# A change to a kernel

A Trainium2 kernel in Tile. Each change is traced through the code before it is run; then its result is given, and at the end why.

## The inputs

From the reference program:

~~~python
D_MODEL = 1024
BATCH = 1
SEQ = 2048
DEPTH = 1
MIX_WIDTH = 2 * D_MODEL
GDN_WIDTH = MIX_WIDTH // 2
MLSTM_WIDTH = MIX_WIDTH - GDN_WIDTH
GDN_HEADS = 8
GDN_DK = GDN_WIDTH // GDN_HEADS
GDN_DV = GDN_WIDTH // GDN_HEADS
MLSTM_HEADS = 8
MLSTM_DV = MLSTM_WIDTH // MLSTM_HEADS
MLSTM_DQK = MLSTM_DV // 2
CONV_K = 5
CHUNK = 64
RMS_EPS = 1e-6
L2_EPS = 1e-6
GDN_IN_SIZES = (GDN_WIDTH, GDN_WIDTH, GDN_WIDTH, GDN_WIDTH, 2 * GDN_HEADS, 2 * GDN_HEADS)
MLSTM_IN_SIZES = (MLSTM_HEADS * MLSTM_DQK, MLSTM_HEADS * MLSTM_DQK, MLSTM_WIDTH, MLSTM_WIDTH, MLSTM_WIDTH, 4 * MLSTM_HEADS)
GDN_IN = sum(GDN_IN_SIZES)
MLSTM_IN = sum(MLSTM_IN_SIZES)
IN_WIDTH = GDN_IN + MLSTM_IN
kernel_name = 'hybrid_gdn_mlstm_bidir_block'
_drawn_inputs = setup_inputs
def setup_inputs(seed: int = 0) -> dict:
    key = jax.random.key(seed)
    ks = jax.random.split(key, 16)
    f32 = jnp.float32
    x = jax.random.normal(ks[0], (BATCH, SEQ, D_MODEL), f32)
    norm_pre_w = 1.0 + 0.02 * jax.random.normal(ks[1], (DEPTH, D_MODEL), f32)
    w_in = jax.random.normal(ks[2], (DEPTH, D_MODEL, IN_WIDTH), f32) * (D_MODEL ** -0.5)
    gdn_conv_w = jax.random.normal(ks[3], (DEPTH, CONV_K, 3 * GDN_WIDTH), f32) * (CONV_K ** -0.5)
    gdn_a_log = jnp.log(jax.random.uniform(ks[4], (DEPTH, 2, GDN_HEADS), f32, 1.0, 16.0))
    dt = jnp.exp(jax.random.uniform(ks[5], (DEPTH, 2, GDN_HEADS), f32, float(np.log(1e-3)), float(np.log(1e-1))))
    gdn_dt_bias = dt + jnp.log(-jnp.expm1(-dt))
    gdn_norm_w = 1.0 + 0.02 * jax.random.normal(ks[6], (DEPTH, GDN_DV), f32)
    mlstm_conv_w = jax.random.normal(ks[7], (DEPTH, CONV_K, 2 * MLSTM_HEADS * MLSTM_DQK), f32) * (CONV_K ** -0.5)
    i_bias = 0.1 * jax.random.normal(ks[8], (DEPTH, 2, MLSTM_HEADS), f32)
    f_bias = jnp.linspace(3.0, 6.0, MLSTM_HEADS, dtype=f32) + 0.1 * jax.random.normal(ks[9], (DEPTH, 2, MLSTM_HEADS), f32)
    mlstm_gate_bias = jnp.concatenate([i_bias, f_bias], axis=1)
    mlstm_norm_w = 1.0 + 0.02 * jax.random.normal(ks[10], (DEPTH, MLSTM_WIDTH), f32)
    w_out = jax.random.normal(ks[11], (DEPTH, MIX_WIDTH, D_MODEL), f32) * (MIX_WIDTH ** -0.5)
    norm_post_w = 1.0 + 0.02 * jax.random.normal(ks[12], (DEPTH, D_MODEL), f32)
    return {'x': x, 'norm_pre_w': norm_pre_w, 'w_in': w_in, 'gdn_conv_w': gdn_conv_w,
            'gdn_a_log': gdn_a_log, 'gdn_dt_bias': gdn_dt_bias, 'gdn_norm_w': gdn_norm_w,
            'mlstm_conv_w': mlstm_conv_w, 'mlstm_gate_bias': mlstm_gate_bias, 'mlstm_norm_w': mlstm_norm_w,
            'w_out': w_out, 'norm_post_w': norm_post_w}
def setup_inputs(seed=0):
    import zlib
    import numpy as np
    out = dict(_drawn_inputs(seed))
    spreads = {}
    factors = {}
    for name, (base, spread) in spreads.items():
        noise = np.random.default_rng([zlib.crc32(name.encode()), seed]).standard_normal(out[name].shape)
        drawn = base * np.exp(spread * noise) if base else spread * noise
        out[name] = jnp.asarray(drawn.astype(out[name].dtype))
    for name, factor in factors.items():
        out[name] = (out[name] * factor).astype(out[name].dtype)
    return out
~~~

## The kernel

This version passes the check below. Parts that the changes do not touch are left out, as marked.

~~~python
from contextlib import ExitStack
import concourse.bass as bass
import concourse.tile as tile
from concourse import mybir
from concourse.masks import make_identity
from concourse._compat import with_exitstack
F32 = mybir.dt.float32
F32R = mybir.dt.float32r
AF = mybir.ActivationFunctionType
ALU = mybir.AluOpType
PSUM = bass.MemoryType.PSUM
DRAM = bass.MemoryType.DRAM
P = 128
TB = 512
# ... lines 15 to 34 left out
):
    nc = tc.nc
    S, D = x.shape[1], x.shape[2]
    H = D // P
    KC = D // P
    NC = S // P
    NB = S // TB
    CB = TB // P
    U = 2 * H
    GW = H * P
# ... lines 45 to 47 left out
    const = ctx.enter_context(tc.tile_pool(name="const", bufs=1, reuse_waits="tile"))
    cstack = ctx.enter_context(ExitStack())
    cols = cstack.enter_context(tc.tile_pool(name="cols", bufs=1, reuse_waits="tile"))
    dram = ctx.enter_context(tc.tile_pool(name="dram", bufs=1, space=DRAM))
    uq_d = [dram.tile([P, 2, NC, 2, P], F32, name=f"uq_d{h}") for h in range(H)]
    kv_d = [dram.tile([P, NC, 4, P], F32, name=f"kv_d{h}") for h in range(H)]
    ax_d = [dram.tile([P, NC, 96], F32, name=f"ax_d{h}") for h in range(H)]
    zg_d = [dram.tile([P, S], F32, name=f"zg_d{h}") for h in range(2 * H)]
# ... lines 56 to 62 left out
    ident = const.tile([P, P], F32, name="ident")
# ... lines 64 to 68 left out
    npre = const.tile([P, KC], F32, name="npre")
# ... lines 70 to 95 left out
    def flat(t):
        return t.rearrange("p a b -> p (a b)")
    def run(gen):
        for _ in gen:
            pass
    def lead(fill):
        for _ in range(6 * KC):
            next(fill, None)
    def chain(gens):
        for g_ in gens:
            yield from g_
    def weave(side, fill, n_side, n_fill, extra=iter(()), every=1):
        i = 0
        for _ in side:
            i += 1
            for _ in range(n_fill * i // n_side - n_fill * (i - 1) // n_side):
                next(fill, None)
            if i % every == 0:
                next(extra, None)
        run(extra)
    def finish_block(pool, ps, tag, o, so, b, zslot, eps_col, gain):
        rs = pool.tile([P, CB], F32, tag="rs", name="rs")
        if eps_col is None:
            nc.vector.tensor_scalar(
                out=rs, in0=so, scalar1=1.0 / P, scalar2=EPS, op0=ALU.mult, op1=ALU.add
            )
        else:
            nc.vector.scalar_tensor_tensor(
                out=rs, in0=so, scalar=1.0 / P, in1=eps_col, op0=ALU.mult, op1=ALU.add
            )
        nc.gpsimd.tensor_tensor(out=rs, in0=rs, in1=mhalf[:, :CB], op=ALU.pow)
        zt = pool.tile([P, TB], F32, tag="zg", name="zt")
        nc.sync.dma_start(out=zt, in_=zg_d[zslot][:, b * TB : (b + 1) * TB])
        nc.gpsimd.tensor_tensor(
            out=o, in0=o, in1=rs.unsqueeze(2).broadcast_to([P, CB, P]), op=ALU.mult
        )
        def rest():
            pt = ps.tile([P, TB], F32, tag=tag, name="pt")
            for i in range(CB):
                nc.tensor.transpose(pt[:, i * P : (i + 1) * P], o[:, i, :], ident)
            if gain is None:
                nc.vector.tensor_tensor(out=zt, in0=zt, in1=pt, op=ALU.mult)
            else:
                nc.vector.scalar_tensor_tensor(
                    out=zt, in0=pt, scalar=gain, in1=zt, op0=ALU.mult, op1=ALU.mult
                )
            nc.sync.dma_start(
                out=cat_d[:, b * CB : (b + 1) * CB, zslot, :],
                in_=zt.rearrange("p (c i) -> p c i", i=P),
            )
        return rest
    with ExitStack() as p1:
        hpool = p1.enter_context(tc.tile_pool(name="hpool", bufs=1, reuse_waits="tile"))
        wpool = p1.enter_context(tc.tile_pool(name="wpool", bufs=4, reuse_waits="tile"))
        ps_a = p1.enter_context(tc.tile_pool(name="ps_a", bufs=3, space=PSUM, reuse_waits="tile"))
        ps_t = p1.enter_context(tc.tile_pool(name="ps_t", bufs=2, space=PSUM, reuse_waits="tile"))
        hh, hl = [], []
        for b in range(NB):
            hh.append(hpool.tile([P, KC, TB], F32R, name=f"hh{b}"))
            hl.append(hpool.tile([P, KC, TB], F32R, name=f"hl{b}"))
        with tc.tile_pool(name="xp", bufs=2, reuse_waits="tile") as xp:
            for src, n, dst in ((gdn_conv_w, n_gct, gcw), (mlstm_conv_w, n_mct, mcw)):
                raw = xp.tile([5 * n, P], F32, tag="cwr", name="cwr")
                nc.sync.dma_start(out=raw, in_=src[0].rearrange("k (t p) -> (k t) p", p=P))
                pt = ps_t.tile([P, TB], F32, tag="tr", name="pt")
                nc.tensor.transpose(pt[:, : 5 * n], raw, ident[: 5 * n, : 5 * n])
                nc.vector.tensor_copy(out=dst, in_=pt[:, : 5 * n])
            for b in range(NB):
# ... lines 164 to 170 stand in the diff
                    nc.scalar.activation(out=sq, in_=xt, func=AF.Square, accum_out=ss)
                    nc.vector.tensor_scalar(
                        out=ss, in0=ss, scalar1=1.0 / D, scalar2=EPS, op0=ALU.mult, op1=ALU.add
                    )
                    rs = xp.tile([P, 1], F32, tag=f"rs{i}", name="rs")
                    nc.gpsimd.tensor_tensor(out=rs, in0=ss, in1=mhalf[:, 0:1], op=ALU.pow)
                    nc.vector.tensor_scalar(
                        out=xt, in0=xt, scalar1=rs, scalar2=None, op0=ALU.mult
                    )
                    xs.append(xt)
                for k in range(KC):
                    pt = ps_t.tile([P, TB], F32, tag="tr", name="pt")
                    for i in range(CB):
                        nc.tensor.transpose(
                            pt[:, i * P : (i + 1) * P], xs[i][:, k * P : (k + 1) * P], ident
                        )
                    nc.scalar.activation(
                        out=hh[b][:, k, :], in_=pt, func=AF.Copy, scale=npre[:, k : k + 1]
                    )
                    nc.vector.scalar_tensor_tensor(
# ... lines 191 to 200 stand in the diff
            halves = []
            for k0 in range(0, KC, KH):
                wh = wpool.tile([P, KH, P], F32R, tag="wh", name="wh")
                wl = wpool.tile([P, KH, P], F32R, tag="wl", name="wl")
                n = sum(w for _, w in segs)
                for j0 in range(0, KH, KR):
# ... lines 207 to 217 left out
                        o += w
                    js = slice(j0, j0 + KR)
                    nc.scalar.copy(out=wh[:, js], in_=raw)
                    nc.gpsimd.tensor_tensor(
                        out=wl[:, js], in0=raw, in1=wh[:, js].bitcast(F32), op=ALU.subtract
                    )
# ... lines 224 to 231 stand in the diff
        for h in range(H):
            order += [[(M0 + 2 * QW + i * GW + h * P, P)] for i in (1, 2)]
        ready = []
        def take_w(c0):
            while len(ready) < 2 and order:
                segs = order.pop(0)
                ready.append((segs[0][0], load_w(segs)))
            at, w = ready.pop(0)
            assert at == c0
            return w
# ... lines 242 to 247 left out
        def project(w, b):
            ps = ps_a.tile([P, TB], F32, tag="acc", name="acc")
            for k in range(KC):
                wh, wl = w[k // KH]
                for i, (l, r) in enumerate(((wh, hh), (wh, hl), (wl, hh))):
                    nc.tensor.matmul(
                        ps, l[:, k % KH, :], r[b][:, k, :],
                        start=(k == 0 and i == 0), stop=(k == KC - 1 and i == 2),
                    )
                    yield
            flush()
            return ps
        def whole(gen):
            try:
                while True:
                    next(gen)
            except StopIteration as e:
                return e.value
        dstack = p1.enter_context(ExitStack())
        dpool = dstack.enter_context(tc.tile_pool(name="dpool", bufs=1, reuse_waits="tile"))
        gdn = p1.enter_context(ExitStack())
        c1 = gdn.enter_context(tc.tile_pool(name="c1", bufs=1, reuse_waits="tile"))
        nG = c1.tile([P, U, NC], F32, name="nG")
        sc = c1.tile([P, U, NC], F32, name="sc")
        beta = c1.tile([P, U, NC], F32, name="beta")
        ssk = c1.tile([P, H, NC], F32, name="ssk")
# ... lines 274 to 281 stand in the diff
                t = go.tile([P, P], F32, name=name)
                nc.gpsimd.affine_select(
                    out=t, in_=full, compare_op=op, fill=0.0, base=base,
                    pattern=[[pattern, P]], channel_multiplier=cm,
                )
                return t
            tri_f = tri("tri_f", 1, -1)
            tri_b = tri("tri_b", -1, 1)
            anti = tri("anti", 1, 1, base=-(P - 1), op=ALU.is_equal)
            sel_f = tri("sel_f", 0, 1, base=-(P - 1), op=ALU.is_equal)
            sel_b = tri("sel_b", 0, 1, base=0, op=ALU.is_equal)
            iv = go.tile([P, U, NC], F32, name="iv")
            lf = go.tile([P, U, NC], F32, name="lf")
            g = go.tile([P, U, NC], F32, name="g")
            ga = gs.enter_context(tc.tile_pool(name="ga", bufs=1, reuse_waits="tile"))
            grow = ga.tile([NG, S], F32, name="grow")
            gc = ga.tile([P, NG, NC], F32, name="gc")
# ... lines 299 to 305 stand in the diff
                        pt[:, i * NG : (i + 1) * NG], grow[:, c * P : (c + 1) * P], ident[:NG, :NG]
                    )
                nc.vector.tensor_copy(
# ... lines 309 to 314 stand in the diff
            nc.vector.tensor_tensor(out=Y[:, 0:U], in0=gc[:, 0:U], in1=bc(dtb), op=ALU.add)
            nc.vector.tensor_scalar(
                out=Y[:, U : 2 * U], in0=gc[:, U : 2 * U], scalar1=-1.0, scalar2=None, op0=ALU.mult
            )
            nc.vector.tensor_tensor(out=iv, in0=gc[:, 2 * U : 3 * U], in1=bc(mgb[:, 0:U]), op=ALU.add)
            nc.vector.scalar_tensor_tensor(
# ... lines 321 to 323 left out
            Yf = flat(Y)
# ... lines 325 to 331 left out
            nc.vector.tensor_scalar(out=uu, in0=ee, scalar1=1.0, scalar2=None, op0=ALU.add)
            nc.scalar.activation(out=ll, in_=uu, func=AF.Ln)
            nc.vector.scalar_tensor_tensor(
                out=ee, in0=uu, scalar=-1.0, in1=ee, op0=ALU.add, op1=ALU.subtract
# ... lines 336 to 338 left out
            nc.vector.scalar_tensor_tensor(
                out=ll, in0=Yf, scalar=0.0, in1=ll, op0=ALU.max, op1=ALU.add
# ... lines 341 to 345 left out
            nc.vector.tensor_scalar(out=flat(g), in0=flat(g), scalar1=-1.0, scalar2=None, op0=ALU.mult)
            nc.scalar.activation(out=beta, in_=Y[:, U : 2 * U], func=AF.Exp, scale=-1.0)
            nc.vector.tensor_scalar(
                out=lf, in0=Y[:, 2 * U : 3 * U], scalar1=-1.0, scalar2=None, op0=ALU.mult
            )
# ... lines 351 to 357 stand in the diff
                return v
            def to_rows(t, dst):
                f = flat(t)
                n = U * NC
                rt = gp.tile([P, -(-n // P), P], F32, tag="rt", name="rt")
# ... lines 363 to 377 stand in the diff
                out=flat(neG), in0=flat(neG), scalar1=-1.0, scalar2=None, op0=ALU.mult
            )
# ... lines 380 to 395 stand in the diff
                            nc.tensor.matmul(
# ... lines 397 to 426 stand in the diff
            nc.vector.memset(mp, 0.0)
            nc.vector.tensor_copy(out=mp[:, :H, 1:NC], in_=mL[:, :H, 0 : NC - 1])
            nc.vector.tensor_copy(out=mp[:, H:, 0 : NC - 1], in_=mL[:, H:, 1:NC])
            t1 = gp.tile([P, U, NC], F32, name="t1")
# ... lines 431 to 439 stand in the diff
            nc.scalar.activation(out=wkc, in_=wkc, func=AF.Exp)
            nc.vector.tensor_scalar(out=flat(wkc), in0=flat(wkc), scalar1=0.125, scalar2=None, op0=ALU.mult)
            nc.vector.tensor_tensor(out=t2, in0=t2, in1=mp, op=ALU.add)
            nc.scalar.activation(out=dec, in_=t2, func=AF.Exp)
            nc.vector.tensor_scalar(
# ... lines 445 to 451 stand in the diff
            def finish(raw, b):
                acc = place(b)
                nc.scalar.activation(
                    out=acc, in_=raw[:, 0:TB], func=AF.Copy, scale=cw[:, ct : ct + 1]
                )
                for t in range(1, 5):
                    nc.vector.scalar_tensor_tensor(
                        out=acc, in0=raw[:, t : t + TB],
                        scalar=cw[:, t * n_ct + ct : t * n_ct + ct + 1], in1=acc,
                        op0=ALU.mult, op1=ALU.add,
                    )
                nc.scalar.activation(out=acc, in_=acc, func=AF.Silu)
                later.append(lambda: consume(acc, b))
            for b in range(NB):
                ps = yield from project(w, b)
                raw = pool.tile([P, TB + 4], F32, tag="raw", name="raw", bufs=3)
                nc.scalar.copy(out=raw[:, 2 : 2 + TB], in_=ps)
# ... lines 469 to 476 left out
            finish(prev, NB - 1)
        def transposed(src):
            pt = ps_t.tile([P, CB, P], F32, tag="tr", name="pt")
            for j in range(CB):
                nc.tensor.transpose(pt[:, j, :], src[:, j * P : (j + 1) * P], ident)
# ... lines 482 to 488 left out
        def bcol(t, u, cs, w=P):
            return t[:, u, cs].unsqueeze(2).broadcast_to([P, cs.stop - cs.start, w])
        def interleave(parts):
            seqs = [[g_, n, 0] for g_, n in parts]
            total = max(n for _, n in parts)
            for i in range(1, total + 1):
                for s_ in seqs:
                    while s_[2] < s_[1] * i // total:
                        s_[2] += 1
                        if next(s_[0], s_) is s_:
                            s_[2] = 10**9
            for g_, _ in parts[1:]:
                for _ in g_:
                    pass
        def diag_inverse(h):
            hp, PU = 4 * NC, 8 * NC
            L = dpool.tile([P, 32, 32], F32, tag="L", name="L", bufs=1)
            M = dpool.tile([P, 32, 32], F32, tag="M", name="M", bufs=1)
            tmp = dpool.tile([P, 16 * 16], F32, tag="tmp", name="tmp", bufs=1)
# ... lines 508 to 520 left out
            for j in range(31):
                n, m = 31 - j, j + 1
                tv = tmp[:PU, : n * m].rearrange("p (n m) -> p n m", m=m)
                nc.vector.tensor_tensor(
                    out=tv, in0=L[:PU, j, j + 1 : 32].unsqueeze(2).broadcast_to([PU, n, m]),
                    in1=M[:PU, j : j + 1, 0:m].broadcast_to([PU, n, m]), op=ALU.mult,
# ... lines 527 to 531 left out
                if j % 4 == 3:
                    yield
            nc.scalar.copy(out=L[:PU], in_=M[:PU].rearrange("p j i -> p i j"))
            for b in range(4):
# ... lines 536 to 538 left out
                ab = ax_d[h][bs].rearrange("j c i -> c j i")
# ... lines 540 to 550 left out
        ps_k = gps.enter_context(tc.tile_pool(name="ps_k", bufs=3, space=PSUM, reuse_waits="tile"))
        with tc.tile_pool(name="cpool", bufs=2, reuse_waits="tile") as cpool:
            def new_acc(b):
                return cpool.tile([P, TB], F32, tag="acc", name="cacc")
            def gdn_k(h):
                def consume(so, b):
                    cs = slice(b * CB, (b + 1) * CB)
                    nc.sync.dma_start(
                        out=kv_d[h][:, cs, 0, :], in_=so.rearrange("p (c i) -> p c i", i=P)
                    )
                    pt = transposed(so)
                    e = ssk[:, h, cs]
                    sumsq(cpool, pt, e)
                    nc.vector.tensor_scalar(out=e, in0=e, scalar1=EPS, scalar2=None, op0=ALU.add)
# ... lines 565 to 572 left out
                    tk = cpool.tile([P, CB, P], F32, tag="tk", name="tk", bufs=3)
                    nc.scalar.copy(out=tk, in_=pt)
                    nc.sync.dma_start(out=kv_d[h][:, cs, 1, :], in_=tk)
                yield from conv_tile(cpool, GW + h * P, gcw, n_gct, H + h, new_acc, consume)
            def gdn_q(h):
                kqs = {}
                def place(b):
                    kq = cpool.tile([P, 2, TB], F32, tag="kq", name="kq")
# ... lines 581 to 586 left out
                def consume(so, b):
                    kq = kqs.pop(b)
                    cs = slice(b * CB, (b + 1) * CB)
                    nc.sync.dma_start(
                        out=kv_d[h][:, cs, 3, :], in_=so.rearrange("p (c i) -> p c i", i=P)
                    )
                    sq = cpool.tile([P, TB], F32, tag="tk", name="sq", bufs=3)
                    nc.scalar.activation(out=sq, in_=so, func=AF.Square)
                    pt = ps_t.tile([P, CB, P], F32, tag="tr", name="pt")
# ... lines 596 to 599 left out
                    nc.vector.tensor_scalar(
                        out=ssq[:, h, cs], in0=pt[:, 0, :CB], scalar1=EPS, scalar2=EPS * P,
                        op0=ALU.add, op1=ALU.mult,
                    )
                    E = []
                    for d in range(2):
                        u = d * H + h
                        e = cpool.tile([P, CB, P], F32, tag=f"E{d}", name="E")
# ... lines 608 to 611 left out
                        nc.gpsimd.tensor_tensor(out=e, in0=e, in1=bcol(nG, u, cs), op=ALU.add)
                        nc.gpsimd.affine_select(
                            out=e, in_=e, compare_op=ALU.is_ge, fill=NEG, base=0,
# ... lines 615 to 618 left out
                        E.append(e)
                    PB = 2
                    for c0 in range(0, CB, PB):
                        T2 = [
                            cpool.tile([P, PB, 2, P], F32, tag="T2", name="T2", bufs=T2B)
                            for _ in range(2)
                        ]
                        for i in range(PB):
# ... lines 627 to 630 left out
                            for d in range(2):
                                u = d * H + h
                                nc.vector.scalar_tensor_tensor(
                                    out=T2[d][:, i], in0=pk, scalar=sc[:, u, c : c + 1],
                                    in1=E[d][:, c0 + i].unsqueeze(1).broadcast_to([P, 2, P]),
# ... lines 636 to 640 left out
                yield from conv_tile(cpool, h * P, gcw, n_gct, h, place, consume)
            def gdn_v(h):
                def consume(so, b):
                    cs = slice(b * CB, (b + 1) * CB)
                    pt = transposed(so)
                    tk = cpool.tile([P, CB, P], F32, tag="tk", name="tk", bufs=3)
# ... lines 647 to 666 stand in the diff
                run(parts[0][0])
            flush()
        gdn.close()
        def macc(b):
            return mpool.tile([P, TB], F32, tag="acc", name="cacc")
        def m_k(i):
            def consume(so, b):
                cs = slice(b * CB, (b + 1) * CB)
                pt = transposed(so)
                nc.sync.dma_start(
                    out=mkq_d[i].rearrange("j p c s i -> (j p) c s i")[:, cs, 0, :],
                    in_=so.rearrange("p (c i) -> p c i", i=P),
                )
                for j in range(2):
                    h, hs = 2 * i + j, slice(j * 64, (j + 1) * 64)
                    tk = mpool.tile([P, CB, 2, 64], F32, tag="tk", name="tk", bufs=3)
                    for d in range(2):
                        nc.vector.tensor_tensor(
                            out=tk[:, :, d, :], in0=pt[:, :, hs],
                            in1=bcol(wkc, d * H + h, cs, 64), op=ALU.mult,
                        )
                    nc.sync.dma_start(
                        out=mwv_d[h][:, cs, 0:P], in_=tk.rearrange("p c d k -> p c (d k)")
                    )
            yield from conv_tile(mpool, M0 + QW + i * P, mcw, n_mct, H // 2 + i, macc, consume)
        def m_q(i):
            def consume(so, b):
                cs = slice(b * CB, (b + 1) * CB)
                bs = slice(b * TB, (b + 1) * TB)
                nc.sync.dma_start(
                    out=mkq_d[i].rearrange("j p c s i -> (j p) c s i")[:, cs, 1, :],
                    in_=so.rearrange("p (c i) -> p c i", i=P),
                )
                for d in range(2):
                    ib = mpool.tile([P, TB], F32, tag="ib", name="ib")
                    u = d * H + 2 * i
                    nc.sync.dma_start(
                        out=ib,
                        in_=in_d[u : u + 2, bs].unsqueeze(1).broadcast_to([2, 64, TB]),
                    )
                    nc.gpsimd.tensor_tensor(out=ib, in0=ib, in1=so, op=ALU.mult)
                    nc.sync.dma_start(out=mqe_d[i][:, d, :, bs], in_=ib)
            yield from conv_tile(mpool, M0 + i * P, mcw, n_mct, i, macc, consume)
        def m_v(h):
            def consume(vt, b):
                pt = transposed(vt)
                tk = mpool.tile([P, CB, P + 1], F32, tag="raw", name="tv", bufs=3)
                nc.gpsimd.memset(tk[:, :, P : P + 1], 1.0)
                nc.vector.tensor_copy(out=tk[:, :, 0:P], in_=pt)
                nc.sync.dma_start(
                    out=mwv_d[h][:, b * CB : (b + 1) * CB, P : 2 * P + 1], in_=tk
                )
            w = take_w(M0 + 2 * QW + h * P)
            for b in range(NB):
                ps = yield from project(w, b)
                vt = mpool.tile([P, TB], F32, tag="acc", name="vt")
                nc.scalar.copy(out=vt, in_=ps)
                later.append(lambda vt=vt, b=b: consume(vt, b))
        def m_oz(h):
            sg = []
            w = take_w(M0 + 2 * QW + GW + h * P)
            for b in range(NB):
                ps = yield from project(w, b)
                sg.append(mpool.tile([P, TB], F32, tag="sg", name="sg", bufs=NB))
                nc.scalar.activation(out=sg[b], in_=ps, func=AF.Sigmoid)
            w = take_w(M0 + 2 * QW + 2 * GW + h * P)
            for b in range(NB):
                ps = yield from project(w, b)
                zt = mpool.tile([P, TB], F32, tag="zt", name="zt")
                nc.scalar.activation(out=zt, in_=ps, func=AF.Silu)
                nc.vector.scalar_tensor_tensor(
                    out=zt, in0=zt, scalar=mnw[:, h : h + 1], in1=sg[b],
                    op0=ALU.mult, op1=ALU.mult,
                )
                nc.sync.dma_start(out=zg_d[H + h][:, b * TB : (b + 1) * TB], in_=zt)
        def merge(h):
            AX = inv.tile([P, NC, 96], F32, tag="AX", name="AX", bufs=AXB)
            nc.sync.dma_start(out=AX, in_=ax_d[h])
            def mm(o_, l, r):
                nc.tensor.matmul(o_, l, r, start=True, stop=True)
            for q in range(0, NC, MC):
# ... lines 748 to 758 left out
                yield
# ... lines 760 to 777 left out
                yield
# ... lines 779 to 782 left out
                yield
# ... lines 784 to 792 left out
                yield
        done = []
        def scan(h):
            ob, so, left, ready = {}, {}, {}, done[:]
            done.clear()
            st = [None, None]
            for t in range(NC):
                cs, kv, uq, ps = (t, NC - 1 - t), [], [], []
                us = [(d * H + h, c) for d, c in enumerate(cs)]
                for d, c in enumerate(cs):
                    kv.append(sp.tile([P, 4, P], F32, tag="kv", name="kv", bufs=4))
                    nc.sync.dma_start(out=kv[d], in_=kv_d[h][:, c])
                    uq.append(sp.tile([P, 2, P], F32, tag="uq", name="uq", bufs=4))
                    nc.sync.dma_start(out=uq[d], in_=uq_d[h][:, d, c])
                    ps.append(ps_s.tile([P, 3, P], F32, tag="st", name="ps"))
                r = [kv[d][:, 2, :] for d in range(2)]
                if t > 0:
                    for d in range(2):
                        nc.tensor.matmul(ps[d][:, 0], kv[d][:, 0, :], st[d], start=True, stop=True)
                    for d, (u, c) in enumerate(us):
                        r[d] = sp.tile([P, P], F32, tag=f"r{d}", name="r", bufs=1)
                        nc.vector.scalar_tensor_tensor(
                            out=r[d], in0=ps[d][:, 0], scalar=neG[:, u, c : c + 1],
                            in1=kv[d][:, 2, :], op0=ALU.mult, op1=ALU.add,
                        )
                    yield
                for d in range(2):
                    nc.tensor.matmul(ps[d][:, 1], uq[d][:, 1, :], r[d], start=True, stop=True)
                w = []
                for d, (u, c) in enumerate(us):
                    w.append(sp.tile([P, 2, P], F32, tag=f"w{d}", name="w", bufs=1))
                    if t < NC - 1:
                        nc.vector.tensor_scalar(
                            out=w[d][:, 1], in0=ps[d][:, 1], scalar1=tail[:, u, c : c + 1],
                            scalar2=None, op0=ALU.mult,
                        )
                    nc.scalar.copy(out=w[d][:, 0], in_=ps[d][:, 1])
                yield
                po = ps_o.tile([P, 2, 2, P], F32, tag="o", name="po")
                sn = []
                for d, (u, c) in enumerate(us):
                    if t < NC - 1:
                        nc.tensor.matmul(ps[d][:, 2], kv[d][:, 1, :], w[d][:, 1], start=True, stop=True)
                for d, (u, c) in enumerate(us):
                    if t < NC - 1:
                        sn.append(sp.tile([P, P], F32, tag=f"S{d}", name="sn"))
                        if t > 0:
                            nc.vector.scalar_tensor_tensor(
                                out=sn[d], in0=st[d], scalar=eGL[:, u, c : c + 1], in1=ps[d][:, 2],
                                op0=ALU.mult, op1=ALU.add,
                            )
                        else:
                            nc.vector.tensor_copy(out=sn[d], in_=ps[d][:, 2])
                for d in range(2):
                    if t > 0:
                        nc.tensor.matmul(po[:, d, 0], kv[d][:, 3, :], st[d], start=True, stop=True)
                    nc.tensor.matmul(po[:, d, 1], uq[d][:, 0, :], w[d][:, 0], start=True, stop=True)
                st = sn
                while ready and ready[0][0] <= h * NC + t:
                    ready.pop(0)[1]()
                for d, c in enumerate(cs):
                    b = c // CB
                    if b not in ob:
                        ob[b] = sp.tile([P, CB, P], F32, tag="ob", name="ob", bufs=NB + 1)
                        so[b] = sp.tile([P, CB], F32, tag="so", name="so", bufs=NB + 1)
                        left[b] = 2 * CB
                    oc = ob[b][:, c % CB]
                    left[b] -= 1
                    eg = neG[:, us[d][0], c : c + 1]
                    if t == 0:
                        nc.scalar.mul(out=oc, in_=po[:, d, 1], mul=-1.0)
                    elif t < NC // 2:
                        nc.scalar.activation(out=oc, in_=po[:, d, 0], func=AF.Copy, scale=eg)
                        nc.vector.tensor_tensor(out=oc, in0=oc, in1=po[:, d, 1], op=ALU.subtract)
                    else:
                        nc.vector.scalar_tensor_tensor(
                            out=oc, in0=po[:, d, 0], scalar=eg, in1=oc, op0=ALU.mult, op1=ALU.add
                        )
                        nc.vector.tensor_tensor(out=oc, in0=oc, in1=po[:, d, 1], op=ALU.subtract)
                        junk = sp.tile([P, P], F32, tag="junk", name="junk", bufs=1)
                        nc.scalar.activation(
                            out=junk, in_=oc, func=AF.Square, accum_out=so[b][:, c % CB : c % CB + 1]
                        )
                    if left[b] == 0:
                        rest = finish_block(
                            sp, ps_t, "tr", ob[b], so[b], b, h,
                            ssq[:, h, b * CB : (b + 1) * CB], gnw,
                        )
                        ready.append((h * NC + t + 2, rest))
                yield
            done.extend(ready)
        MC, AXB = 4, 1
        with ExitStack() as st_:
            inv = st_.enter_context(tc.tile_pool(name="inv", bufs=1, reuse_waits="tile"))
            ps_m = st_.enter_context(tc.tile_pool(name="ps_m", bufs=3, space=PSUM, reuse_waits="tile"))
            mpool = st_.enter_context(tc.tile_pool(name="mpool", bufs=2, reuse_waits="tile"))
            late = list(range(n_early, H))
            fill = chain(
                [g_ for i in range(H // 2) for g_ in (m_k(i), m_q(i))] + [m_v(h) for h in range(H)]
            )
            n = 2 * H * NB * 3 * KC
            with tc.manual_schedule(engines={mybir.EngineType.PE}):
                lead(fill)
                sides = [(merge(h), 4 * (NC // MC)) for h in range(H)]
                weave(
                    chain([g_ for g_, _ in sides[:n_early]]), fill, 4 * NC // MC * H, n,
                    chain([diag_inverse(h) for h in late]), 2,
                )
                weave(chain([g_ for g_, _ in sides[n_early:]]), fill, 4 * NC // MC * H, n)
                run(fill)
                flush()
        dstack.close()
        with ExitStack() as st_:
            sp = st_.enter_context(tc.tile_pool(name="sp", bufs=2, reuse_waits="tile"))
            ps_s = st_.enter_context(tc.tile_pool(name="ps_s", bufs=2, space=PSUM, reuse_waits="tile"))
            ps_o = st_.enter_context(tc.tile_pool(name="ps_o", bufs=1, space=PSUM, reuse_waits="tile"))
            mpool = st_.enter_context(tc.tile_pool(name="npool", bufs=2, reuse_waits="tile"))
            fill = chain([m_oz(h) for h in range(H)])
            with tc.manual_schedule(engines={mybir.EngineType.PE}):
                lead(fill)
                weave(
                    chain([scan(h) for h in range(H)]), fill,
                    H * (3 * NC - 1), (2 * H * NB * 3 - 6) * KC,
                )
                run(fill)
                flush()
                for _, f in done:
                    f()
    with ExitStack() as p2:
        VW = P + 1
        DW = min(512, D)
        ND = D // DW
        NA = min(N_AHEAD, NC)
        wo = p2.enter_context(tc.tile_pool(name="wo", bufs=1, side="right", reuse_waits="tile"))
        cp = p2.enter_context(tc.tile_pool(name="cp", bufs=2, side="right", reuse_waits="tile"))
        acc = [wo.tile([P, D], F32, name=f"acc{c}") for c in range(NA)]
        def load_wo(pool, e):
            a = pool.tile([P, D], F32R, name=f"woh{e}")
            b_ = pool.tile([P, D], F32R, name=f"wol{e}")
# ... lines 932 to 949 left out
        def product(po, parts, n, g, first, last):
            ch, cl = parts
# ... lines 952 to 960 left out
        def ahead(ps):
            for e in range(H):
                load_wo(wo, e)
            parts = load_cat(cp, 0, 0)
            for c in range(NA):
# ... lines 966 to 970 left out
                parts = nxt
        with ExitStack() as st_:
            ms = st_.enter_context(tc.tile_pool(name="ms", bufs=2, reuse_waits="tile"))
            ps_m = st_.enter_context(tc.tile_pool(name="ps_m", bufs=1, space=PSUM, reuse_waits="tile"))
            ps_c = st_.enter_context(tc.tile_pool(name="ps_c", bufs=1, space=PSUM, reuse_waits="tile"))
            ps_q = st_.enter_context(tc.tile_pool(name="ps_q", bufs=2, space=PSUM, reuse_waits="tile"))
            ps_n = st_.enter_context(tc.tile_pool(name="ps_n", bufs=2, space=PSUM, reuse_waits="tile"))
            ps_o = st_.enter_context(tc.tile_pool(name="ps_o", bufs=2, space=PSUM, reuse_waits="tile"))
# ... lines 979 to 1049 left out
            def core():
# ... lines 1051 to 1055 left out
                for k, (h, c) in enumerate(items):
# ... lines 1057 to 1071 left out
                    if c % CB == CB - 1:
                        o = ms.tile([P, CB, P], F32, tag="o", name="o", bufs=3)
                        so = ms.tile([P, CB], F32, tag="so", name="so", bufs=3)
# ... lines 1075 to 1104 left out
            fill = ahead(ps_o)
# ... lines 1106 to 1111 left out
        w2 = p2.enter_context(tc.tile_pool(name="w2", bufs=1, reuse_waits="tile"))
        wk_ = p2.enter_context(tc.tile_pool(name="wk4", bufs=2, reuse_waits="tile"))
        ps4 = p2.enter_context(tc.tile_pool(name="ps4", bufs=8, space=PSUM, reuse_waits="tile"))
# ... lines 1115 to 1118 left out
        def finish_chunk(c, pos):
# ... lines 1120 to 1134 left out
            for n in range(ND):
                ns = slice(n * DW, (n + 1) * DW)
                xt = wk_.tile([P, DW], F32, tag="xt", name="xt", bufs=3)
# ... lines 1138 to 1147 left out
        for c in rest[:2]:
            lead[c] = out_tiles()
            parts = load_cat(cp, c, 0)
            for n in range(ND):
                run(product(lead[c][n], parts, n, 0, True, False))
        for c in rest[:2] + list(range(NA)) + rest[2:]:
            if c in lead:
                pos = lead[c]
            else:
                pos = out_tiles()
                if c >= NA:
                    parts = load_cat(cp, c, 0)
                    for n in range(ND):
                        run(product(pos[n], parts, n, 0, True, False))
            parts = load_cat(wk_, c, 1)
# ... lines 1163 to 1174 left out
def kernel(**inputs):
# ... lines 1176 to 1182 left out
    for name in _INS:
        a = _np.ascontiguousarray(inputs[name])
        arrays[f"in_{name}_dram"] = a
        args.append(nc.dram_tensor(f"in_{name}_dram", a.shape, _mybir.dt.from_np(a.dtype), kind="ExternalInput").ap())
    dt = _mybir.dt.from_np(_np.dtype("float32"))
    args.append(nc.dram_tensor("out_0_dram", inputs["x"].shape, dt, kind="ExternalOutput").ap())
# ... lines 1189 to 1192 left out
~~~

## The check

Each version is built for the chip and then run in the instruction-level simulator with its race detector on. The run must end, and the outputs must be finite and agree with the reference within bounds. A version can fail by a data race, a semaphore race, a deadlock, NaN or inf, wrong values, a read of memory that it has not written, or a refusal by the build. The simulator fills memory that was never written with NaN and refuses most reads of bytes that still belong to an earlier tile. Tile gives a tile its slot at its first write; tiles of one tag take their slots in the order in which the code first writes them, while other ready work may be reordered; a deadlock over slots is found when the kernel is built. The race detector takes semaphore waits and drains, with what follows from them, as order. Queue order serves between TensorE's matmuls and transposes, except in the row-tile case below; on another engine it does not order a compute instruction's write after an earlier compute instruction's read, whatever the distance. It also counts as data races, when nothing orders them, two engines on one PSUM bank and 32-partition quadrant, reads included; two matmuls from different row tiles of one tiling mode into one bank and quadrant; and two Pool instructions in which different Q7 cores both read or both write the same 16 partitions, the cores being counted from each operand's start partition. A wait on an engine's compute instruction covers its earlier compute instructions. Most reads of SBUF or PSUM bytes last written under another tensor's name are refused, padding included.

## Change 1, to the kernel above

~~~diff
--- before.py
+++ after.py
@@ -164,7 +164,7 @@
                 xs = []
                 for i in range(CB):
                     r0 = (b * CB + i) * P
-                    xt = xp.tile([P, D], F32, tag="xt", name="xt", bufs=CB + 2)
+                    xt = xp.tile([P, D], F32, tag="xt", name="xt", bufs=2 * CB + 1)
                     nc.sync.dma_start(out=xt, in_=x2[r0 : r0 + P, :])
                     sq = xp.tile([P, D], F32, tag="sq", name="sq", bufs=1)
                     ss = xp.tile([P, 1], F32, tag=f"ss{i}", name="ss")
@@ -191,10 +191,7 @@
                         out=hl[b][:, k, :], in0=pt, scalar=npre[:, k : k + 1],
                         in1=hh[b][:, k, :].bitcast(F32), op0=ALU.mult, op1=ALU.subtract,
                     )
-            zero = xp.tile([P, NC, 96], F32, tag="zero", name="zero", bufs=1)
-            nc.gpsimd.memset(zero, 0.0)
-            for a in ax_d:
-                nc.sync.dma_start(out=a, in_=zero)
+        NZ = H // 2
         KH = max(1, KC // 2)
         KR = max(1, KC // 4)
         def load_w(segs):
@@ -224,8 +221,9 @@
                 halves.append((wh, wl))
             return halves
         order = [[(4 * GW, 4 * H), (M0 + 2 * QW + 3 * GW, 4 * H)]]
+        order += [[(3 * GW + h * P, P)] for h in range(NZ)]
         for h in range(H):
-            order += [[(i * GW + h * P, P)] for i in (1, 0, 2, 3)]
+            order += [[(i * GW + h * P, P)] for i in (1, 0, 2, 3) if i < 3 or h >= NZ]
         for i in range(H // 2):
             order += [[(M0 + QW + i * P, P)], [(M0 + i * P, P)]]
         order += [[(M0 + 2 * QW + h * P, P)] for h in range(H)]
@@ -274,8 +272,18 @@
         nk = c1.tile([P, H, NC], F32, name="nk")
         wg = take_w(4 * GW)
         NG = 8 * H
-        gs = ExitStack()
-        with tc.tile_pool(name="go", bufs=1, reuse_waits="tile") as go:
+        def gdn_z(h, pool, bufs):
+            w = take_w(3 * GW + h * P)
+            for b in range(NB):
+                ps = yield from project(w, b)
+                zt = pool.tile([P, TB], F32, tag="tk", name="zt", bufs=bufs)
+                nc.scalar.activation(out=zt, in_=ps, func=AF.Silu)
+                nc.sync.dma_start(out=zg_d[h][:, b * TB : (b + 1) * TB], in_=zt)
+        def gates(go, gs, psg):
+            zero = go.tile([P, 96], F32, name="zero")
+            nc.gpsimd.memset(zero, 0.0)
+            for a in ax_d:
+                nc.sync.dma_start(out=a, in_=zero.unsqueeze(1).broadcast_to([P, NC, 96]))
             full = go.tile([P, P], F32, name="full")
             nc.gpsimd.memset(full, 1.0)
             def tri(name, pattern, cm, base=0, op=ALU.is_ge):
@@ -299,7 +307,9 @@
             for b in range(NB):
                 ps = whole(project(wg, b))
                 nc.scalar.copy(out=grow[:, b * TB : (b + 1) * TB], in_=ps[:NG, :])
-                pt = ps_t.tile([P, TB], F32, tag="tr", name="pt")
+            yield KC
+            for b in range(NB):
+                pt = psg.tile([P, TB], F32, tag="tr", name="pt")
                 for i in range(CB):
                     c = b * CB + i
                     nc.tensor.transpose(
@@ -309,6 +319,7 @@
                     out=gc[:, :, b * CB : (b + 1) * CB].rearrange("p g c -> p c g"),
                     in_=pt[:, : CB * NG].rearrange("p (c g) -> p c g", g=NG),
                 )
+            yield 8 * KC
             def bc(v):
                 return v.unsqueeze(2).broadcast_to([P, U, NC])
             Y = ga.tile([P, 3 * U, NC], F32, name="Y")
@@ -351,7 +362,7 @@
             gs.close()
             gp = gs.enter_context(tc.tile_pool(name="gp", bufs=1, reuse_waits="tile"))
             def per_dir(lhs_f, lhs_b, rhs):
-                pt = ps_t.tile([P, TB], F32, tag="tr", name="pt")
+                pt = psg.tile([P, TB], F32, tag="tr", name="pt")
                 v = pt[:, : U * NC].rearrange("p (u c) -> p u c", c=NC)
                 nc.tensor.matmul(v[:, :H], lhs_f, rhs[:, :H], start=True, stop=True)
                 nc.tensor.matmul(v[:, H:], lhs_b, rhs[:, H:], start=True, stop=True)
@@ -363,15 +374,20 @@
                 dv = dst.rearrange("u (c i) -> (u c) i", i=P)
                 for i in range(0, n, P):
                     w = min(P, n - i)
-                    pt = ps_t.tile([P, TB], F32, tag="tr", name="pt")
+                    pt = psg.tile([P, TB], F32, tag="tr", name="pt")
                     nc.tensor.transpose(pt[:w, :P], f[:, i : i + w], ident)
                     nc.vector.tensor_copy(out=rt[:w, i // P, :], in_=pt[:w, :P])
                     nc.sync.dma_start(out=dv[i : i + w], in_=rt[:w, i // P, :])
             G = gp.tile([P, U, NC], F32, name="G")
             nc.vector.tensor_copy(out=G, in_=per_dir(tri_f, tri_b, g))
             nc.vector.tensor_scalar(out=flat(nG), in0=flat(G), scalar1=-1.0, scalar2=None, op0=ALU.mult)
+            bb = gp.tile([P, U, NC], F32, name="bb")
+            nc.vector.tensor_copy(out=bb, in_=per_dir(tri_f, tri_b, lf))
+            yield KC
             gl = gp.tile([P, U, NC], F32, name="gl")
             nc.vector.tensor_copy(out=gl, in_=per_dir(sel_f, sel_b, G))
+            bL = gp.tile([P, U, NC], F32, name="bL")
+            nc.vector.tensor_copy(out=bL, in_=per_dir(sel_f, sel_b, bb))
             nc.scalar.activation(out=eGL, in_=gl, func=AF.Exp)
             nc.scalar.activation(out=neG, in_=G, func=AF.Exp)
             nc.vector.tensor_scalar(
@@ -380,16 +396,28 @@
             nc.vector.tensor_tensor(out=gl, in0=gl, in1=G, op=ALU.subtract)
             nc.scalar.activation(out=tail, in_=gl, func=AF.Exp)
             to_rows(G, grow_d)
+            yield KC
             mcol = gp.tile([P, U, NC], F32, name="mcol")
-            for d, rhs in ((0, ident), (1, anti)):
-                pm = ps_t.tile([P, TB], F32, tag="tr", name="pm")
-                v = pm[:, : NC * U].rearrange("p (c u) -> p c u", u=U)
-                last = None
-                for q in range(NB):
-                    rl = gp.tile([U, TB], F32, tag="rl", name="rl", bufs=2)
-                    ri = gp.tile([U, TB], F32, tag="ri", name="ri", bufs=2)
+            mrev = gp.tile([P, H, NC], F32, name="mrev")
+            last, wait = [None, None], []
+            def columns(mr, q, d):
+                pm = psg.tile([P, TB], F32, tag="tr", name="pm")
+                v = pm[:, : CB * U].rearrange("p (c u) -> p u c", u=U)
+                for i in range(CB):
+                    nc.tensor.transpose(
+                        pm[:, i * U : (i + 1) * U], mr[:, i * P : (i + 1) * P], ident[:U, :U]
+                    )
+                if d == 0:
+                    nc.vector.tensor_copy(out=mcol[:, :H, q * CB : (q + 1) * CB], in_=v[:, :H])
+                else:
+                    for i in range(CB):
+                        nc.vector.tensor_copy(out=mrev[:, :, NC - 1 - q * CB - i], in_=v[:, H:, i])
+            for q in range(NB):
+                for d, rhs in ((0, ident), (1, anti)):
+                    rl = gp.tile([U, TB], F32, tag=f"rl{d}", name="rl", bufs=2)
+                    ri = gp.tile([U, TB], F32, tag=f"ri{d}", name="ri", bufs=2)
                     for src, dst in ((lf, rl), (iv, ri)):
-                        pt = ps_t.tile([P, TB], F32, tag="tr", name="pt")
+                        pt = psg.tile([P, TB], F32, tag="tr", name="pt")
                         for i in range(CB):
                             c = q * CB + i
                             c = c if d == 0 else NC - 1 - c
@@ -397,30 +425,24 @@
                                 pt[:U, i * P : (i + 1) * P], src[:, :, c], rhs, start=True, stop=True
                             )
                         nc.vector.tensor_copy(out=dst, in_=pt[:U, :])
-                    mr = gp.tile([U, TB], F32, tag="mr", name="mr", bufs=2)
+                        yield KC // 2
+                    mr = gp.tile([U, TB], F32, tag=f"mr{d}", name="mr", bufs=2)
                     nc.vector.tensor_tensor_scan(
                         out=mr, data0=rl, data1=ri,
-                        initial=0.0 if q == 0 else last[:, TB - 1 : TB], op0=ALU.add, op1=ALU.max,
-                    )
-                    last = mr
-                    for i in range(CB):
-                        c = q * CB + i
-                        c = c if d == 0 else NC - 1 - c
-                        nc.tensor.transpose(v[:, c, :], mr[:, i * P : (i + 1) * P], ident[:U, :U])
-                if d == 0:
-                    nc.vector.tensor_copy(
-                        out=mcol[:, :H].rearrange("p u c -> p c u"), in_=v[:, :, :H]
-                    )
-                else:
-                    mrev = gp.tile([P, H, NC], F32, name="mrev")
-                    nc.vector.tensor_copy(out=mrev.rearrange("p u c -> p c u"), in_=v[:, :, H:])
-                    pt = ps_t.tile([P, TB], F32, tag="tr", name="pt")
-                    nc.tensor.matmul(pt[:, : H * NC], anti, flat(mrev), start=True, stop=True)
-                    nc.vector.tensor_copy(out=flat(mcol[:, H:]), in_=pt[:, : H * NC])
-            bb = gp.tile([P, U, NC], F32, name="bb")
-            nc.vector.tensor_copy(out=bb, in_=per_dir(tri_f, tri_b, lf))
-            bL = gp.tile([P, U, NC], F32, name="bL")
-            nc.vector.tensor_copy(out=bL, in_=per_dir(sel_f, sel_b, bb))
+                        initial=0.0 if q == 0 else last[d][:, TB - 1 : TB],
+                        op0=ALU.add, op1=ALU.max,
+                    )
+                    last[d] = mr
+                    wait.append((mr, q, d))
+                    if len(wait) > 1:
+                        columns(*wait.pop(0))
+            yield KC
+            columns(*wait.pop(0))
+            yield KC
+            pt = psg.tile([P, TB], F32, tag="tr", name="pt")
+            nc.tensor.matmul(pt[:, : H * NC], anti, flat(mrev), start=True, stop=True)
+            nc.vector.tensor_copy(out=flat(mcol[:, H:]), in_=pt[:, : H * NC])
+            yield KC
             mL = gp.tile([P, U, NC], F32, name="mL")
             nc.vector.tensor_copy(out=mL, in_=per_dir(sel_f, sel_b, mcol))
             mp = gp.tile([P, U, NC], F32, name="mp")
@@ -431,9 +453,11 @@
             t2 = gp.tile([P, U, NC], F32, name="t2")
             nc.vector.tensor_tensor(out=cb, in0=iv, in1=bb, op=ALU.subtract)
             nc.vector.tensor_tensor(out=t1, in0=bb, in1=mcol, op=ALU.subtract)
+            yield KC
             to_rows(t1, rv_d)
             nc.vector.tensor_tensor(out=t1, in0=t1, in1=mp, op=ALU.add)
             nc.scalar.activation(out=t1, in_=t1, func=AF.Exp)
+            yield 2 * KC
             to_rows(t1, in_d)
             nc.vector.tensor_tensor(out=t2, in0=bL, in1=mL, op=ALU.subtract)
             nc.vector.tensor_tensor(out=wkc, in0=t2, in1=cb, op=ALU.add)
@@ -445,7 +469,17 @@
                 out=flat(em), in0=flat(mcol), scalar1=-1.0, scalar2=88.0, op0=ALU.mult, op1=ALU.min
             )
             nc.scalar.activation(out=em, in_=em, func=AF.Exp)
-            gs.close()
+        with ExitStack() as st_:
+            zpool = st_.enter_context(tc.tile_pool(name="zpool", bufs=2, reuse_waits="tile"))
+            psg = st_.enter_context(tc.tile_pool(name="psg", bufs=3, space=PSUM, reuse_waits="tile"))
+            go = st_.enter_context(tc.tile_pool(name="go", bufs=1, reuse_waits="tile"))
+            gs = st_.enter_context(ExitStack())
+            fill = chain([gdn_z(h, zpool, 3) for h in range(NZ)])
+            with tc.manual_schedule(engines={mybir.EngineType.PE}):
+                for n in gates(go, gs, psg):
+                    for _ in range(n):
+                        next(fill, None)
+                run(fill)
         def conv_tile(pool, c0, cw, n_ct, ct, place, consume):
             w = take_w(c0)
             prev = None
@@ -647,20 +681,14 @@
                     nc.vector.tensor_tensor(out=tk, in0=pt, in1=bcol(nk, h, cs), op=ALU.mult)
                     nc.sync.dma_start(out=kv_d[h][:, cs, 2, :], in_=tk)
                 yield from conv_tile(cpool, 2 * GW + h * P, gcw, n_gct, 2 * H + h, new_acc, consume)
-            def gdn_z(h):
-                w = take_w(3 * GW + h * P)
-                for b in range(NB):
-                    ps = yield from project(w, b)
-                    zt = cpool.tile([P, TB], F32, tag="tk", name="zt", bufs=3)
-                    nc.scalar.activation(out=zt, in_=ps, func=AF.Silu)
-                    nc.sync.dma_start(out=zg_d[h][:, b * TB : (b + 1) * TB], in_=zt)
             def gdn_head(h):
                 yield from gdn_k(h)
                 yield from gdn_q(h)
                 yield from gdn_v(h)
-                yield from gdn_z(h)
+                if h >= NZ:
+                    yield from gdn_z(h, cpool, 3)
             for h in range(H):
-                parts = [(gdn_head(h), 4 * NB * 3 * KC)]
+                parts = [(gdn_head(h), (4 if h >= NZ else 3) * NB * 3 * KC)]
                 if 0 < h <= n_early:
                     parts.append((diag_inverse(h - 1), 9))
                 interleave(parts)
~~~

### Trace

1. The hunks in order.
 - `xt` goes from 6 to 9 slots of 4096 B.
 - The [P, NC, 96] `zero` leaves `xp`, and `NZ` = 4 appears.
 - `order` puts the z weights of heads 0..3 directly after the gate weights.
 - `gdn_z` moves up and takes a pool. `gates` becomes a generator with pools `go` and `psg` and the ExitStack `gs`, and writes `ax_d` from a broadcast [P, 96] `zero`.
 - The gate projections and their transposes become two loops, with `psg` replacing `ps_t`.
 - `bb` and `bL` move earlier. The two scans interleave under tags `rl0/rl1`, `ri0/ri1`, `mr0/mr1`, and `columns` runs one step late.
 - A new block opens `zpool`, `psg`, `go`, `gs` and weaves z with the gates under a manual PE order.
 - `gdn_head` skips z for h < 4, and its count becomes 3 or 4.

2. Weight order. `wg = take_w(4 * GW)` loads gates and z0, two halves each, so all four `wh`/`wl` slots are used. `gdn_z(0)` then takes z0 and loads z1 into the gate slots. Its first step follows the `yield KC` placed after all four `whole(project(wg, b))`, so those slots are released by earlier PE work. The last trip, `gdn_z(3)`, takes z3 and prefetches k of head 0. Heads 0..3 then take `(1, 0, 2)`, matching k, q, v, and heads 4..7 add 3. Every `assert at == c0` holds.

3. PSUM. `ps_a` has 3 banks, `ps_t` 2, `psg` 3: eight in all, the number the Trainium skill gives. `ps_k` opens only after the `with` block ends. Each `psg` tile is [P, 512] fp32, one bank.

4. Could `psg` or the `mr` tags lock? q=0, d=0: two `pt` tiles are filled and copied, the scan writes mr0(0), and `wait` holds one entry. q=0, d=1: after scan mr1(0), `columns(mr0(0))` runs. Middle, q=2, d=0: the scan writes mr0(2), needing mr0(0)'s slot. Its readers, `columns` and the scan at q=1 through `last[0]`, precede it. Last, q=3, d=1: `columns(mr0(3))` runs, and the final `columns(*wait.pop(0))` handles mr1(3). No `psg` tile stays open over another tile's wait, so no cycle is visible.

5. Are the values kept? `v` is `p (c u) -> p u c` over CB·U = 64 columns. Forward, `mcol[:, :H, q*CB:(q+1)*CB]` gets chunks in order. Backward, index i goes to `NC - 1 - q * CB - i`, from 15 at q=0, i=0 down to 0 at q=3, i=3. All 16 columns of `mrev` are written before `flat(mrev)` is read. Values agree with the removed form.

6. Moved reads. `per_dir(tri_f, tri_b, lf)` runs after `lf` is written from `Y`, and `bL` reads the finished `bb`. `cb`, `t1`, `t2` still follow both. `to_rows(t1, rv_d)` reads `t1` before the in-place add; Tile tracks that write after read.

7. `ax_d` zeroing. The source is [P, NC, 96] with step 0 in the middle. The Trainium skill's DMA page lets a source repeat; each destination element is named once. Later `ax_d` writers are DMAs on tracked DRAM tiles, so zeroing precedes them.

8. SBUF in phase `xp`. `hpool` is 8 × 16384 = 131072. `wh` and `wl` are 2 × 4 × 2048 = 16384. `xp` is 36864 + 4096 + 1024 plus small columns, about 42500. That gives 189956 before raw weights and constants, and does not by itself overflow.

9. SBUF in the gate phase is new: `zpool` now lies under it and the scan tags have doubled. In bytes per partition:
 - `hpool` 131072; `wh`/`wl` 16384; one raw weight slot at least 1024: 148480.
 - `dpool`, opened before `c1` and still open: `L` 4096, `M` 4096, `tmp` 1024 = 9216. `c1`: 3 × 1024 + 2 × 512 = 4096. Running 161792.
 - `zpool`: `tk` 3 × 2048 = 6144. Running 167936.
 - `go`: `full` 512, five triangles 2560, `iv`, `lf`, `g` 3072, `zero` 384 = 6528. Running 174464.
 - `gp`: `rt` 1024; `G`, `bb`, `gl`, `bL`, `mcol`, `mL`, `mp`, `t1`, `t2` 9216; `mrev` 512; six tags × 2 × 2048 = 24576. Together 35328. Running 209792.

10. What lies under all of these? `eGL`, `neG`, `tail` and `ssq` are read in `scan`, and `wkc` in `m_k`, all after `gdn.close()`, so they likely do not sit in `c1` or `gp`: 4 × 1024 + 512 = 4608. `ident` is 512, `gcw` 480, `mcw` 160, `npre` 32. Total 215584 without `dec`, `em`, `cb`, whose declarations are left out. The Trainium skill's SBUF page puts usable space at about 208 KiB, 212992 bytes. The excess is at least 2592, and 5664 with those three.

11. Does the earlier code contradict the count? Its `gp` had `rl`, `ri`, `mr` once (12288) and no `zpool`, so the same phase was about 18.8 kB smaller and fitted. The `cpool` phase, from `acc` 4096, `raw` 6192, `tk` 6144, `kq` 8192, `E0`/`E1` 8192 and three `T2` slots 6144, reaches at least 161792 + 38960 + 5792 = 206544, below the limit. The sum is consistent with a passing kernel.

12. Could something in the list be absent at that moment? `ga` is closed before `gp` and is not counted. The tiles of `dpool` are first written later, in `diag_inverse`. If its 9216 bytes were not reserved while the pool is open, the phase would be 206368, or 209440 with the three columns, and would fit narrowly. The pool is opened beneath `c1` and stays open until `dstack.close()`, so reserved space is the more natural reading, though not printed.

13. Weighing. Order, values, PSUM and slots close. The space sum exceeds the usable bytes when the open `dpool` is counted. The likeliest failure is a build refusal for lack of SBUF in `gp`; the doubt is the reservation of `dpool`. If it fits, a pass is expected, with the late `columns` read of `mr` the riskiest access, closed by `wait.append((mr, q, d))` and two slots per direction.

Verdict before the run: the build refuses it (chance of passing: 42 in 100).

### Result

The version was refused by the build.

~~~text
ValueError: Not enough space for pool "gp" with 34.5 kb per partition, max_allocated=0 in MemoryType.SB. There was 27.40625 kb per partition left
  Pool allocated at kernel.py:363
  line 1218, in kernel: kernel_body(tc, *args)
~~~

## Trying a fix

Steps 9 and 10 found this fault: step 9's 35328 bytes are the 34.5 kb of pool "gp". Only 27.40625 kb, 28064 bytes, is left, so 7264 must go. Single slots for `rl{d}` and `ri{d}` free 8192 and keep the interleaved scans.

~~~diff
--- before.py
+++ after.py
@@ -415,6 +415,6 @@
             for q in range(NB):
                 for d, rhs in ((0, ident), (1, anti)):
-                    rl = gp.tile([U, TB], F32, tag=f"rl{d}", name="rl", bufs=2)
-                    ri = gp.tile([U, TB], F32, tag=f"ri{d}", name="ri", bufs=2)
+                    rl = gp.tile([U, TB], F32, tag=f"rl{d}", name="rl", bufs=1)
+                    ri = gp.tile([U, TB], F32, tag=f"ri{d}", name="ri", bufs=1)
                     for src, dst in ((lf, rl), (iv, ri)):
                         pt = psg.tile([P, TB], F32, tag="tr", name="pt")
~~~

`gp` falls to 27136 bytes, 26.5 kb, 928 bytes inside the space left. A copy into `rl0` or `ri0` now waits for that direction's previous scan, already emitted and needing no later copy, so no cycle arises. `mr{d}` keeps two slots because a scan reads `last[d]` while writing the next. The risk is a fault that the refusal hid in the manual PE order or the moved reads; none is visible, so a pass is likely. Chance of passing: 85 in 100.

The patched version passed the check.

The run confirms that 26.5 kb fits and that the hidden risk named in the forecast did not show; the patched version was not run on a chip. The patch cures the fault for the check. The copy into `rl{d}` or `ri{d}`, on VectorE like the scan, cannot go ahead of the previous scan of that direction. The interleaved scans, the two `mr{d}` slots and `zpool` stay.

## Why change 1 failed

The deciding rule is that a pool has to fit beside every pool open beneath it; it comes from the build's message. `dpool` was opened before `c1` and is still open, although `diag_inverse` writes its tiles only later. The change adds 12288 bytes of scan tags to `gp` and, beneath it, 6144 of `zpool` and 384 of `zero` in `go`; without these 18816 bytes the same count leaves `gp` 11552 bytes to spare.

On a chip. The build refuses this version, so no program exists and nothing reaches a chip.

The trace in hindsight. Steps 9 and 10 decided the case, and step 9's request for `gp` is exact. The shortfall of "at least 2592", or 5664 with `dec`, `em`, `cb`, is a lower bound; the true one is 7264. If all three lie below and 212992 is the limit, 1600 more bytes sit in left-out tiles. On step 12's doubt, the space left fits the reading that `dpool` was held before any write. Step 9's raw weight slot, step 10's three columns and step 11's three `T2` slots rest on left-out lines. The patched version passed with the order, PSUM use, scan interleaving and values of steps 2 to 5 unchanged, which bears those steps out for the check.

To carry over. When a change opens a pool or adds tags or slots inside a phase, add up in bytes every pool still open beneath the innermost one, including one whose tiles are first written later, and compare what that sum leaves of the usable space with what the innermost pool asks for.
